# A change to a kernel

A Trainium2 kernel in Tile for eight cores. Each change is traced through the code before it is run; then its result is given, and at the end why.

## The inputs

From the reference program:

~~~python
D_MODEL = 1024
BATCH = 1
SEQ = 1024
DEPTH = 1
CHUNK = 64
Q_BLOCK = 128
RET_HEADS = 4
RET_DK = 128
RET_DV = 256
RET_QK = RET_HEADS * RET_DK
RET_V = RET_HEADS * RET_DV
FOX_HEADS = 8
FOX_DH = 128
FOX_W = FOX_HEADS * FOX_DH
D_FF = (((8 * D_MODEL + 2) // 3 + 255) // 256) * 256
ROPE_THETA = 10000.0
EPS = 1e-6
SPLIT = (RET_QK, RET_QK, RET_V, RET_V, FOX_W, FOX_W, FOX_W, FOX_HEADS, D_MODEL, D_MODEL)
D_IN = 2 * RET_QK + 2 * RET_V + 3 * FOX_W + FOX_HEADS + 2 * D_MODEL
kernel_name = "hybrid_retention_fox_gated_block"
_drawn_inputs = setup_float32
def setup_float32(seed: int = 0) -> dict:
    key = jax.random.key(0)
    ks = jax.random.split(key, 16)
    f32 = jnp.float32
    L, D = DEPTH, D_MODEL
    nrm = lambda k, shape, fan: jax.random.normal(k, shape, f32) * (fan ** -0.5)
    return {
        "x": jax.random.normal(ks[0], (BATCH, SEQ, D), f32),
        "c": jax.random.normal(ks[1], (BATCH, D), f32),
        "ada_w": nrm(ks[2], (L, D, 6 * D), D) * 0.5,
        "ada_b": 0.01 * jax.random.normal(ks[3], (L, 6 * D), f32),
        "norm1_w": 1.0 + 0.01 * jax.random.normal(ks[4], (L, D), f32),
        "w_in": nrm(ks[5], (L, D, D_IN), D),
        "b_f": 1.0 + 3.0 * jax.random.uniform(ks[6], (L, FOX_HEADS), f32),
        "ret_proj": nrm(ks[7], (L, RET_V, D), RET_V),
        "fox_proj": nrm(ks[8], (L, FOX_W, D), FOX_W),
        "w_out": nrm(ks[9], (L, D, D), D),
        "norm2_w": 1.0 + 0.01 * jax.random.normal(ks[10], (L, D), f32),
        "w_gate": nrm(ks[11], (L, D, D_FF), D),
        "w_up": nrm(ks[12], (L, D, D_FF), D),
        "w_down": nrm(ks[13], (L, D_FF, D), D_FF),
        "norm_f_w": 1.0 + 0.01 * jax.random.normal(ks[14], (D,), f32),
    }
def setup_float32(seed=0):
    import zlib
    import numpy as np
    out = dict(_drawn_inputs(seed))
    spreads = {}
    factors = {'ada_b': 5.68, 'norm1_w': 8.0, 'norm2_w': 8.0, 'norm_f_w': 5.761}
    for name, (base, spread) in spreads.items():
        noise = np.random.default_rng([zlib.crc32(name.encode()), seed]).standard_normal(out[name].shape)
        drawn = base * np.exp(spread * noise) if base else spread * noise
        out[name] = __import__('jax').numpy.asarray(drawn.astype(out[name].dtype))
    for name, factor in factors.items():
        out[name] = (out[name] * factor).astype(out[name].dtype)
    return out
def setup_inputs():
    return {k: jnp.asarray(v).astype(jnp.bfloat16) for k, v in setup_float32(0).items()}
~~~

## The kernel

This version passes the check below.

~~~python
import numpy as np
import ml_dtypes
from concourse import mybir
import concourse.bass as bass
from concourse.libnrt import PhysicalAddress, get_dma_mask_from_physical, logical_to_physical_core_id
BF = mybir.dt.bfloat16
F32 = mybir.dt.float32
F16 = mybir.dt.float16
ACTF = mybir.ActivationFunctionType
ALU = mybir.AluOpType
AX = mybir.AxisListType
G = [list(range(8))]
S = 1024
EPS = 1e-6
def input_shard_spec():
    return {
        "c": (None, ("core_a", "core_b", "hbm")),
        "ada_w": (None, ("core_a", "core_b", "hbm"), None),
    }
def _tables():
    bf = ml_dtypes.bfloat16
    pos = np.arange(1024, dtype=np.float64)
    freqs = 10000.0 ** (-np.arange(64, dtype=np.float64) / 64)
    ang = pos[:, None] * freqs[None, :]
    cs = np.stack([np.cos(ang), np.sin(ang)], 0).reshape(2, 8, 128, 64).transpose(2, 0, 1, 3)
    rot = np.zeros((4, 128, 2, 8, 2, 64))
    for c in range(4):
        g = 1.0 - 2.0 ** (-5.0 - c)
        r = np.arange(128)
        rot[c, :, :, :, 0] = cs * (g ** r)[:, None, None, None]
        rot[c, :, :, :, 1] = cs * (g ** (-1.0 * r) * 128 ** -0.5)[:, None, None, None]
    rot = rot.reshape(4, 128, -1).astype(bf)
    p = np.arange(128)
    ident = np.eye(128)
    neg = np.where(p[None, :] > p[:, None], -1e9, 0.0)
    cb = np.concatenate([ident.astype(bf), neg.astype(bf), ident.astype(np.float16).view(bf)], 1)
    triu = (p[:, None] <= p[None, :]).astype(np.float32)
    cf = np.concatenate([triu, np.ones((128, 128)), ident], 1).astype(np.float32)
    masks = np.zeros((8, 128, 128), np.float64)
    dec = np.zeros((8, 128, 12), np.float32)
    for c in range(8):
        g = 1.0 - 2.0 ** (-5.0 - (c // 2))
        j, i = p[:, None], p[None, :]
        same = (i // 64) == (j // 64)
        masks[c] = np.where(j <= i, 1.0, np.where(same, g ** (2.0 * np.maximum(j - i, 0)), 0.0))
        dec[c, :, 0] = g ** p
        dec[c, :, 1] = g ** (-1.0 * p) * 128 ** -0.5
        dec[c, :, 2] = g ** 128.0
        for r in range(8):
            dec[c, :, 4 + r] = 1.0 if r == c else 0.0
    return rot, cb, cf, masks.astype(bf), dec
def kernel(tc, ins, outs):
    nc = tc.nc
    V, A, P, PE, SY = nc.vector, nc.scalar, nc.gpsimd, nc.tensor, nc.sync
    rot_np, cb_np, cf_np, masks_np, dec_np = _tables()
    t_rot = nc.inline_tensor(rot_np, name="t_rot")
    t_cb = nc.inline_tensor(cb_np, name="t_cb")
    t_cf = nc.inline_tensor(cf_np, name="t_cf")
    t_mk = nc.inline_tensor(masks_np, name="t_mk")
    t_dec = nc.inline_tensor(dec_np, name="t_dec")
    w_in = ins["w_in"][0]
    x = ins["x"][0]
    ada_w = ins["ada_w"][0]
    SC = 128 ** -0.5
    SYNC = mybir.DependencyInfo(mybir.DependencyClass.Sync, mybir.DependencyReason.DATA)
    def kp(ap):
        return ap.rearrange("(k p) n -> p k n", p=128)
    def after(inst, other):
        tc.add_manual_dep(inst.ins, other.ins.name, SYNC, reason="order")
    from contextlib import ExitStack
    es = ExitStack()
    with es:
        pp = es.enter_context(tc.sbuf_pool(name="persist", bufs=1))
        wjp = es.enter_context(tc.sbuf_pool(name="proj", bufs=1))
        ep = es.enter_context(tc.sbuf_pool(name="early", bufs=1))
        psA = es.enter_context(tc.psum_pool(name="psA", bufs=6))
        psB = es.enter_context(tc.psum_pool(name="psB", bufs=1))
        phL = ExitStack()
        bp = phL.enter_context(tc.sbuf_pool(name="late", bufs=1))
        tp = phL.enter_context(tc.sbuf_pool(name="latet", bufs=2))
        es.enter_context(tc.manual_schedule())
        cb = pp.tile([128, 384], BF, name="cb")
        ident, negm, id16 = cb[:, 0:128], cb[:, 128:256], cb[:, 256:384].bitcast(F16)
        smallr = pp.tile([64, 128], BF, name="smallr")
        smallc = pp.tile([128, 64], F32, name="smallc")
        modA = pp.tile([128, 16], F32, name="modA")
        modB = pp.tile([128, 32], F32, name="modB")
        a1 = pp.tile([128, 8], F32, name="a1")
        a2 = pp.tile([128, 8], F32, name="a2")
        g1h = pp.tile([128, 8], F32, name="g1h")
        g2b = pp.tile([128, 1024], BF, name="g2b")
        wfb = pp.tile([128, 1024], BF, name="wfb")
        xrT = pp.tile([128, 8, 128], BF, name="xrT")
        yrT = pp.tile([128, 8, 128], BF, name="yrT")
        yfT = pp.tile([128, 8, 128], BF, name="yfT")
        gates = pp.tile([128, 8, 2, 128], BF, name="gates")
        ones_b = pp.tile([128, 128], BF, name="ones_b")
        wgu = {}
        for t in range(2):
            wgu[0, t] = pp.tile([128, 8, 256], BF, name=f"wgu0_{t}")
        wret = wjp.tile([128, 8, 1024], BF, name="wret", offset=0)
        wfox = wjp.tile([128, 8, 1024], BF, name="wfox", offset=16384)
        KB = 1024
        xs = [ep.tile([128, 1024], BF, name=f"xs{b}", offset=b * 2 * KB) for b in range(8)]
        ada1 = ep.tile([128, 2048], BF, name="ada1", offset=16 * KB)
        ada2 = ep.tile([128, 4096], BF, name="ada2", offset=20 * KB)
        wqk = ep.tile([128, 8, 256], BF, name="wqk", offset=28 * KB)
        wv = ep.tile([128, 8, 129], BF, name="wv", offset=32 * KB)
        wr = ep.tile([128, 8, 512], BF, name="wr", offset=36 * KB)
        wgt = ep.tile([128, 8, 256], BF, name="wgt", offset=44 * KB)
        hT = ep.tile([128, 8, 1024], F16, name="hT", offset=48 * KB)
        cf = bp.tile([128, 384], F32, name="cf")
        triu, ones_f, ident_f = cf[:, 0:128], cf[:, 128:256], cf[:, 256:384]
        rot = bp.tile([128, 2, 8, 2, 64], BF, name="rot")
        mk = bp.tile([128, 128], BF, name="mk")
        dec = bp.tile([128, 12], F32, name="dec")
        bfc = bp.tile([128, 1], BF, name="bfc")
        ccol = bp.tile([128, 1], BF, name="ccol")
        xres = wjp.tile([128, 1024], BF, name="xres", offset=40960)
        queue = []
        def load(out, in_, depth=3, gate=None):
            d = SY.dma_start(out=out, in_=in_)
            if len(queue) >= depth:
                after(d, queue[-depth])
            if gate is not None:
                after(d, gate)
            queue.append(d)
            return d
        apid = nc.scalar.partition_id()
        SY.dma_start(out=ccol[:], in_=ins["c"][0].rearrange("(p o) -> p o", o=1))
        SY.dma_start(out=ada1[:, 0:1024], in_=ada_w[:, 0:1024])
        A.dma_start(out=xres[:], in_=x[bass.ds(apid * 128, 128), :])
        A.dma_start(out=ada1[:, 1024:2048], in_=ada_w[:, 1024:2048])
        pid = nc.sync.partition_id()
        pj = pid // 2
        SY.dma_start(out=smallr[0:48, :], in_=ins["ada_b"][0].rearrange("(k p) -> k p", p=128))
        SY.dma_start(out=smallr[48:56, :], in_=ins["norm1_w"][0].rearrange("(k p) -> k p", p=128))
        SY.dma_start(out=smallr[56:64, :], in_=ins["norm2_w"][0].rearrange("(k p) -> k p", p=128))
        SY.dma_start(out=cb[:], in_=t_cb[:, :])
        SY.dma_start(out=xs[0][:], in_=x[0:128, :])
        SY.dma_start(out=xs[1][:], in_=x[128:256, :])
        SY.dma_start(out=xs[2][:], in_=x[256:384, :])
        P.memset(ones_b[:], 1.0)
        I32 = mybir.dt.int32
        def rsqrt(y, v, t):
            V.tensor_scalar(y.bitcast(I32), v.bitcast(I32), -0.5, 1597463007.0, ALU.mult, ALU.add)
            for _ in range(2):
                V.scalar_tensor_tensor(t, y, -0.5, y, ALU.mult, ALU.mult)
                V.tensor_tensor(t, t, v, ALU.mult)
                V.scalar_tensor_tensor(y, t, 1.5, y, ALU.add, ALU.mult)
        def rsqrt16(y, v, t):
            V.tensor_scalar(y.bitcast(I32), v.bitcast(I32), -0.5, 1597463007.0, ALU.mult, ALU.add)
            for c in (-3.0, -12.0):
                V.scalar_tensor_tensor(t, y, v, y, ALU.mult, ALU.mult)
                last = V.scalar_tensor_tensor(y, t, c, y, ALU.add, ALU.mult)
            return last
        rawA = pp.tile([128, 8, 17], F32, name="rawA")
        rawB = pp.tile([128, 8, 32], F32, name="rawB")
        ssa = pp.tile([128, 8, 8], F32, name="ssa")
        ccs = ExitStack()
        cc = ccs.enter_context(tc.collective(replica_groups=G, shared_outs=[rawA[:], rawB[:], ssa[:], yfT[:], gates[:], yrT[:]], sems=6))
        sems = list(cc.sems)
        def exchange(dst, src, pattern, kind):
            r = sems.pop(0)
            cc.remote_dma_broadcast_einops(dst, src, remote_sem=r, **{kind: pattern})
            cc.wait_inc(r, 16, acquire=[dst])
        cth = bp.tile([128, 1], F32, name="cth")
        cact = bp.tile([128, 1], F16, name="cact")
        mineA = bp.tile([128, 17], F32, name="mineA")
        ss = bp.tile([128, 1], F32, name="ss")
        ss2 = bp.tile([128, 1], F32, name="ss2")
        s1 = bp.tile([128, 4], F32, name="s1")
        junkA = wjp.tile([128, 512], BF, name="junkA", offset=43008)
        junkV = wjp.tile([128, 512], BF, name="junkV", offset=44032)
        junk1 = bp.tile([128, 128], BF, name="junk1")
        A.activation(cth[:], ccol[:], ACTF.Tanh, scale=0.5)
        V.tensor_scalar(cth[:], cth[:], 0.5, 0.5, ALU.mult, ALU.add)
        V.tensor_tensor(cact[:], cth[:], ccol[:], ALU.mult)
        psm = psA.tile([128, 32], F32, name="psm", tag="a")
        for t in range(16):
            PE.matmul(psm[:, t:t + 1], lhsT=ada1[:, t * 128:(t + 1) * 128], rhs=cact[:], start=True, stop=True)
        pst = psA.tile([128, 64], BF, name="pst", tag="a")
        PE.transpose(pst[:], smallr[:], ident[0:64, 0:64])
        A.activation(junkA[:], xres[:, 0:512], ACTF.Square, accum_out=ss[:, 0:1])
        V.tensor_tensor_reduce(junkV[:], xres[:, 512:1024], xres[:, 512:1024], 1.0, 0.0, ALU.mult, ALU.add, ss2[:])
        V.tensor_scalar(s1[:, 0:1], ss[:], ss2[:], 1024 * EPS, ALU.add, ALU.add)
        A.copy(smallc[:], pst[:])
        rsqrt16(mineA[:, 16:17], s1[:, 0:1], s1[:, 2:3])
        cpA = V.scalar_tensor_tensor(mineA[:, 0:16], smallc[:, 0:16], 0.125, psm[:, 0:16], ALU.mult, ALU.add)
        exchange(rawA[:], mineA[:], "R p f -> S p R f", "repeat")
        warm = psB.tile([128, 512], F32, name="warm", tag="b")
        for _ in range(5):
            PE.matmul(warm[:], lhsT=ada1[:, 0:128], rhs=ada1[:, 0:512], start=True, stop=True)
        load(xs[3][:], x[384:512, :], gate=cpA, depth=6)
        load(wqk[:, :, 0:128], kp(w_in[:, bass.ds(pid * 128 + 3072, 128)]), depth=6)
        load(wqk[:, :, 128:256], kp(w_in[:, bass.ds(pid * 128 + 4096, 128)]), depth=6)
        for b in (4, 5):
            load(xs[b][:], x[b * 128:(b + 1) * 128, :], depth=6)
        load(wv[:, :, 0:128], kp(w_in[:, bass.ds(pid * 128 + 5120, 128)]), depth=6)
        load(wv[:, :, 128:129], kp(w_in[:, bass.ds(pid + 6144, 1)]), depth=6)
        load(bfc[:], ins["b_f"][0, bass.ds(pid, 1)].partition_broadcast(128), depth=6)
        for b in (6, 7):
            load(xs[b][:], x[b * 128:(b + 1) * 128, :], depth=6)
        load(wr[:, :, 0:128], kp(w_in[:, bass.ds(pj * 128, 128)]), depth=6)
        load(wr[:, :, 128:256], kp(w_in[:, bass.ds(pj * 128 + 512, 128)]), depth=6)
        load(wr[:, :, 256:384], kp(w_in[:, bass.ds(pid * 128 + 2048, 128)]), depth=6)
        load(wr[:, :, 384:512], kp(w_in[:, bass.ds(pid * 128 + 1024, 128)]), depth=6)
        load(cf[:], t_cf[:, :], depth=6)
        load(dec[:], t_dec[bass.ds(pid, 1), :, :].rearrange("a p f -> (a p) f"), depth=6)
        load(rot[:].rearrange("p a b c d -> p (a b c d)"), t_rot[bass.ds(pj, 1), :, :].rearrange("a p f -> (a p) f"), depth=6)
        load(mk[:], t_mk[bass.ds(pid, 1), :, :].rearrange("a p f -> (a p) f"), depth=6)
        load(ada2[:], ada_w[:, 2048:6144], depth=6)
        load(wgt[:], kp(w_in[:, bass.ds(pid * 256 + 6152, 256)]), depth=6)
        load(wfb[:], ins["norm_f_w"][:].partition_broadcast(128))
        for dst, nm in ((wfox, "fox_proj"), (wret, "ret_proj")):
            for i in range(4):
                load(dst[:, 2 * i:2 * i + 2], kp(ins[nm][0][i * 256:(i + 1) * 256, :]))
        pair = {}
        dg = [wjp.tile([128, 128], F16, name=f"dg{b}", offset=32768 + b * 256) for b in range(8)]
        def xscale(i):
            for b in (2 * i, 2 * i + 1):
                (V if b < 2 else P).tensor_scalar(dg[b][:], id16, rawA[:, b, 16:17], 2.0, ALU.mult, ALU.mult)
        xscale(0)
        xscale(1)
        V.tensor_reduce(modA[:], rawA[:, :, 0:16].rearrange("p r f -> p f r"), AX.X, ALU.add)
        V.scalar_tensor_tensor(a1[:], modA[:, 8:16], 1.0, smallc[:, 48:56], ALU.add, ALU.mult)
        def xtrans(i):
            pair[i] = []
            for h4 in range(4):
                ps = psA.tile([128, 2, 256], F32, name="psx", tag="a")
                for k in range(2):
                    for q in range(2):
                        c = (h4 * 2 + k) * 128
                        PE.matmul(ps[:, k, q * 128:(q + 1) * 128], lhsT=xs[2 * i + q][:, c:c + 128], rhs=dg[2 * i + q][:], start=True, stop=True)
                pair[i].append(ps)
        def xevac(i):
            for h4 in (0, 2, 1, 3):
                for k in range(2):
                    c = h4 * 2 + k
                    if h4 % 2 == 0:
                        V.tensor_scalar(hT[:, c, i * 256:(i + 1) * 256], pair[i][h4][:, k], a1[:, c:c + 1], modA[:, c:c + 1], ALU.mult, ALU.add)
                    else:
                        A.activation(hT[:, c, i * 256:(i + 1) * 256], pair[i][h4][:, k], ACTF.Identity, bias=modA[:, c:c + 1], scale=a1[:, c:c + 1])
        fqk = bp.tile([128, 2, 1024], F16, name="fqk")
        qT, kT = fqk[:, 0], fqk[:, 1]
        def qk(i):
            ps = psA.tile([128, 2, 256], F32, name="psq", tag="a")
            for t in range(2):
                for k in range(8):
                    PE.matmul(ps[:, t], lhsT=wqk[:, k, t * 128:(t + 1) * 128], rhs=hT[:, k, i * 256:(i + 1) * 256], start=k == 0, stop=k == 7)
            A.copy(fqk[:, :, i * 256:(i + 1) * 256], ps[:])
        fv = bp.tile([128, 8, 128], BF, name="fv")
        ffc = bp.tile([128, 8], F32, name="ffc")
        def vgemm(i):
            ps = psA.tile([128, 2, 129], F32, name="psv", tag="a")
            for j in range(2):
                b = 2 * i + j
                for k in range(8):
                    PE.matmul(ps[:, j], lhsT=hT[:, k, b * 128:(b + 1) * 128], rhs=wv[:, k], start=k == 0, stop=k == 7)
            V.tensor_scalar(ffc[:, 2 * i:2 * i + 2], ps[:, :, 128], bfc[:], None, ALU.add)
            V.tensor_copy(fv[:, 2 * i:2 * i + 2], ps[:, :, 0:128])
        xtrans(0)
        xevac(0)
        xtrans(1)
        xevac(1)
        qk(0)
        qk(1)
        xscale(2)
        xtrans(2)
        xevac(2)
        vgemm(0)
        vgemm(1)
        xscale(3)
        xtrans(3)
        xevac(3)
        qk(2)
        vgemm(2)
        vgemm(3)
        fa = bp.tile([128, 8], F32, name="fa")
        fb = bp.tile([128, 8], F32, name="fb")
        lf = bp.tile([128, 8], F32, name="lf")
        pre = bp.tile([128, 8], F32, name="pre")
        zer = bp.tile([128, 8], F32, name="zer")
        P.memset(zer[:], 0.0)
        P.memset(pre[:, 0:1], 0.0)
        V.scalar_tensor_tensor(fa[:], ffc[:], -1.0, ffc[:], ALU.mult, ALU.max)
        A.activation(fa[:], fa[:], ACTF.Exp, scale=-1.0)
        A.activation(fb[:], fa[:], ACTF.Ln, bias=1.0)
        V.scalar_tensor_tensor(lf[:], ffc[:], 0.0, fb[:], ALU.min, ALU.subtract)
        V.tensor_tensor_scan(pre[:, 1:8], lf[:, 0:7], zer[:, 0:7], 0.0, ALU.add, ALU.add)
        qk(3)
        nF = bp.tile([128, 8], F32, name="nF")
        NF = bp.tile([128, 1024], F32, name="NF")
        zr = bp.tile([128, 8, 2, 128], BF, name="zr")
        rth = bp.tile([128, 8, 128], BF, name="rth")
        sgl = bp.tile([128, 8, 128], BF, name="sgl")
        rv = bp.tile([128, 8, 128], BF, name="rv")
        def rblock(b):
            ps = psA.tile([128, 512], F32, name="psr", tag="a")
            for k in range(8):
                PE.matmul(ps[:], lhsT=hT[:, k, b * 128:(b + 1) * 128], rhs=wr[:, k], start=k == 0, stop=k == 7)
            A.copy(zr[:, b], ps[:, 0:256])
            A.activation(rth[:, b], ps[:, 256:384], ACTF.Tanh, scale=0.5)
            V.tensor_copy(rv[:, b], ps[:, 384:512])
            V.scalar_tensor_tensor(sgl[:, b], rth[:, b], 1.0, ps[:, 256:384], ALU.add, ALU.mult)
        qr = bp.tile([128, 8, 2, 128], BF, name="qr")
        def rotary(p):
            bs = slice(p * 2, p * 2 + 2)
            u = tp.tile([128, 2, 2, 64], BF, name="rot_u", tag="rot_u")
            co, si = rot[:, 0, bs], rot[:, 1, bs]
            z1, z2 = zr[:, bs, :, 0:64], zr[:, bs, :, 64:128]
            o1, o2 = qr[:, bs, :, 0:64], qr[:, bs, :, 64:128]
            u2 = tp.tile([128, 2, 2, 64], BF, name="rot_u2", tag="rot_u2")
            V.tensor_tensor(u[:], z2, si, ALU.mult)
            V.tensor_tensor(u2[:], z1, si, ALU.mult)
            V.tensor_tensor(o1, z1, co, ALU.mult)
            V.tensor_tensor(o2, z2, co, ALU.mult)
            V.tensor_tensor(o1, o1, u[:], ALU.subtract)
            V.tensor_tensor(o2, o2, u2[:], ALU.add)
        qkT = bp.tile([128, 2, 1024], BF, name="qkT")
        U = [bp.tile([128, 128], F32, name=f"U{i}") for i in range(5)]
        Sbf = bp.tile([128, 8, 128], BF, name="Sbf")
        sT = bp.tile([128, 8, 128], BF, name="sT")
        ob = bp.tile([128, 8, 128], BF, name="ob")
        sso = bp.tile([128, 8], F32, name="sso")
        yrs = zr[:].rearrange("p a b c -> p (a b c)")[:, 0:1024]
        def ret_trans(p):
            ps = psA.tile([128, 2, 256], BF, name="pstr", tag="a")
            for t in range(2):
                for q in range(2):
                    PE.transpose(ps[:, t, q * 128:(q + 1) * 128], qr[:, 2 * p + q, t], ident)
            A.copy(qkT[:, :, p * 256:(p + 1) * 256], ps[:])
        def ret_kv(p):
            ps = psA.tile([128, 2, 128], F32, name="pskv", tag="a")
            n = 2 if p < 3 else 1
            for q in range(n):
                PE.matmul(ps[:, q], lhsT=qr[:, 2 * p + q, 1], rhs=rv[:, 2 * p + q], start=True, stop=True)
            for q in range(n):
                b = 2 * p + q
                if b == 0:
                    V.tensor_copy(U[1][:], ps[:, 0])
                else:
                    V.scalar_tensor_tensor(U[(b + 1) % 5][:], U[b % 5][:], dec[:, 2:3], ps[:, q], ALU.mult, ALU.add)
                P.tensor_scalar(Sbf[:, b + 1], U[(b + 1) % 5][:], dec[:, 2:3], None, ALU.mult)
        def ret_s(p):
            ps = psA.tile([128, 2, 128], F32, name="pss", tag="a")
            for q in range(2):
                c = (2 * p + q) * 128
                PE.matmul(ps[:, q], lhsT=qkT[:, 1, c:c + 128], rhs=qkT[:, 0, c:c + 128], start=True, stop=True)
            V.tensor_tensor(sT[:, 2 * p:2 * p + 2], ps[:], mk[:].unsqueeze(1).to_broadcast([128, 2, 128]), ALU.mult)
        def ret_o(p):
            ps = psA.tile([128, 2, 128], F32, name="pso", tag="a")
            for q in range(2):
                b = 2 * p + q
                PE.matmul(ps[:, q], lhsT=sT[:, b], rhs=rv[:, b], start=True, stop=b == 0)
                if b:
                    PE.matmul(ps[:, q], lhsT=qkT[:, 0, b * 128:(b + 1) * 128], rhs=Sbf[:, b], start=False, stop=True)
            for q in range(2):
                b = 2 * p + q
                A.activation(junk1[:], ps[:, q], ACTF.Square, accum_out=sso[:, b:b + 1])
            V.tensor_tensor(ob[:, 2 * p:2 * p + 2], ps[:], sgl[:, 2 * p:2 * p + 2], ALU.mult)
        yfs = bp.tile([128, 1024], BF, name="yfs")
        st = {}
        def spans(g):
            out, o = [], 0
            for b in g:
                out.append((b, o, (b + 1) * 128))
                o += (b + 1) * 128
            return out
        def scores(g):
            ps = psB.tile([128, 1024], F32, name="psS", tag="b")
            for b, o, n in spans(g):
                for c0 in range(0, n, 512):
                    c1 = min(n, c0 + 512)
                    last = c1 == n
                    PE.matmul(ps[:, o + c0:o + c1], lhsT=qT[:, b * 128:(b + 1) * 128], rhs=kT[:, c0:c1], start=True, stop=not last)
                    if last:
                        PE.matmul(ps[:, o + n - 128:o + n], lhsT=ident, rhs=negm, start=False, stop=True)
            st[g] = ps
        def logits(g):
            l = tp.tile([128, 1024], F32, name="l", tag="l")
            mn = tp.tile([128, 2], F32, name="mn", tag="mn")
            for i, (b, o, n) in enumerate(spans(g)):
                V.tensor_tensor_reduce(l[:, o:o + n], st[g][:, o:o + n], NF[:, 0:n], -SC, 3.0e38, ALU.add, ALU.min, mn[:, i:i + 1])
            st[g] = (l, mn)
        def expo(g):
            l, mn = st[g]
            pb = tp.tile([128, 1024], BF, name="pb", tag="pb")
            sm = tp.tile([128, 2], F32, name="sm", tag="sm")
            for i, (b, o, n) in enumerate(spans(g)):
                A.activation(pb[:, o:o + n], l[:, o:o + n], ACTF.Exp, bias=mn[:, i:i + 1], scale=-1.0, accum_out=sm[:, i:i + 1])
            st[g] = (pb, sm)
        def norm(g):
            pb, sm = st[g]
            V.reciprocal(sm[:, 0:len(g)], sm[:, 0:len(g)])
            for i, (b, o, n) in enumerate(spans(g)):
                V.tensor_scalar(pb[:, o:o + n], pb[:, o:o + n], sm[:, i:i + 1], None, ALU.mult)
        def trans(g, eng):
            n = sum(w for _, _, w in spans(g))
            pb, sm = st[g]
            pt = psA.tile([128, 1024], BF, name="pt", tag="a")
            for c in range(n // 128):
                PE.transpose(pt[:, c * 128:(c + 1) * 128], pb[:, c * 128:(c + 1) * 128], ident)
            ptb = tp.tile([128, 1024], BF, name="ptb", tag="ptb")
            if eng == "V":
                V.tensor_copy(ptb[:, 0:n], pt[:, 0:n])
            else:
                A.copy(ptb[:, 0:n], pt[:, 0:n])
            st[g] = ptb
        def pv(g):
            ptb = st[g]
            lo = min(g)
            po = psA.tile([128, 256], F32, name="po", tag="a")
            for b, o, n in spans(g):
                for c in range(b + 1):
                    PE.matmul(po[:, (b - lo) * 128:(b - lo + 1) * 128], lhsT=fv[:, c], rhs=ptb[:, o + c * 128:o + (c + 1) * 128], start=c == 0, stop=c == b)
            A.copy(yfs[:, lo * 128:(lo + len(g)) * 128], po[:, 0:len(g) * 128])
        gs = bp.tile([128, 2, 1024], BF, name="gs")
        def gate_gemm(t, r0, r1):
            ps = psA.tile([128, 512], F32, name="psg", tag="a")
            for k in range(8):
                PE.matmul(ps[:, 0:r1 - r0], lhsT=wgt[:, k, t * 128:(t + 1) * 128], rhs=hT[:, k, r0:r1], start=k == 0, stop=k == 7)
            return A.activation(gs[:, t, r0:r1], ps[:, 0:r1 - r0], ACTF.Tanh, scale=0.5)
        rblock(0)
        psf = psA.tile([128, 8], F32, name="psf", tag="a")
        PE.matmul(psf[:], lhsT=triu, rhs=lf[:], start=True, stop=False)
        PE.matmul(psf[:], lhsT=ones_f, rhs=pre[:], start=False, stop=True)
        V.tensor_scalar(nF[:], psf[:], -1.0 / SC, None, ALU.mult)
        rblock(1)
        for h2 in range(2):
            ps = psA.tile([128, 512], F32, name="psnf", tag="a")
            for i in range(4):
                b = h2 * 4 + i
                PE.transpose(ps[:, i * 128:(i + 1) * 128], nF[:, b:b + 1].to_broadcast([128, 128]), ident_f)
            (V.tensor_copy, A.copy)[h2](NF[:, h2 * 512:(h2 + 1) * 512], ps[:])
        groups = [(7,), (6,), (5,), (4,), (3,), (2,), (1, 0)]
        scores(groups[0])
        logits(groups[0])
        expo(groups[0])
        psx2 = psA.tile([128, 8, 128], BF, name="psxr", tag="a")
        for k in range(8):
            PE.transpose(psx2[:, k], xres[:, k * 128:(k + 1) * 128], ident)
        V.tensor_copy(xrT[:], psx2[:])
        rblock(2)
        wout = wjp.tile([128, 8, 1024], BF, name="wout", offset=32768)
        for i in range(4):
            load(wout[:, 2 * i:2 * i + 2], kp(ins["w_out"][0][i * 256:(i + 1) * 256, :]))
        def load_gu(n, gate=None):
            j, t = n // 2, n % 2
            if (j, t) not in wgu:
                wgu[j, t] = ep.tile([128, 8, 256], BF, name=f"wgu{j}_{t}", offset=(n - 2) * 4 * KB)
            nm = ("w_gate", "w_up")[t]
            load(wgu[j, t][:], kp(ins[nm][0][:, j * 256:(j + 1) * 256]), gate=gate)
        for n in range(6):
            load_gu(n)
        def slot(i, first, second, third):
            g = groups[i]
            if i < 6:
                scores(groups[i + 1])
            norm(g)
            if i < 6:
                logits(groups[i + 1])
                expo(groups[i + 1])
            for f, *a in first:
                f(*a)
            if i:
                pv(groups[i - 1])
            for f, *a in second:
                f(*a)
            trans(g, "V" if i % 2 else "A")
            for f, *a in third:
                f(*a)
        def ob_trans(h):
            ps = psA.tile([128, 512], BF, name="psyr", tag="a")
            for q in range(4):
                PE.transpose(ps[:, q * 128:(q + 1) * 128], ob[:, h * 4 + q], ident)
            (V.tensor_copy, A.copy)[h](yrs[:, h * 512:(h + 1) * 512], ps[:])
        def modb1():
            psm2 = psA.tile([128, 32], F32, name="psm", tag="a")
            for t in range(32):
                PE.matmul(psm2[:, t:t + 1], lhsT=ada2[:, t * 128:(t + 1) * 128], rhs=cact[:], start=True, stop=True)
            mineB = bp.tile([128, 32], F32, name="mineB")
            V.tensor_copy(mineB[:], psm2[:])
            exchange(rawB[:], mineB[:], "R p f -> S p R f", "repeat")
        gcol = bp.tile([128, 8], BF, name="gcol")
        def modb2():
            V.tensor_reduce(modB[:], rawB[:].rearrange("p r f -> p f r"), AX.X, ALU.add)
            P.tensor_tensor(modB[:], modB[:], smallc[:, 16:48], ALU.add)
            P.tensor_scalar(a2[:], modB[:, 16:24], 1.0, None, ALU.add)
            P.tensor_tensor(a2[:], a2[:], smallc[:, 56:64], ALU.mult)
            P.tensor_scalar(g1h[:], modB[:, 0:8], 0.5, None, ALU.mult)
            P.tensor_copy(gcol[:], modB[:, 24:32])
            P.tensor_scalar(wfb[:], wfb[:], 2.0, None, ALU.mult)
        slot(0, [(rotary, 0), (rblock, 3)], [], [])
        slot(1, [(rotary, 1), (rblock, 4)], [(rblock, 5)], [(modb1,)])
        slot(2, [(rotary, 2), (ret_trans, 0), (ret_kv, 0), (rblock, 6)], [(rblock, 7)], [])
        for n in range(6, 10):
            load_gu(n)
        slot(3, [(rotary, 3), (ret_trans, 1), (ret_kv, 1), (ret_s, 0), (gate_gemm, 1, 0, 512)], [], [(modb2,)])
        slot(4, [(ret_trans, 2), (ret_kv, 2), (ret_s, 1), (ret_o, 0), (gate_gemm, 1, 512, 1024)], [], [])
        slot(5, [(ret_trans, 3), (ret_kv, 3), (ret_s, 2), (ret_o, 1), (gate_gemm, 0, 0, 256)], [(ret_s, 3), (ret_o, 2)], [(ob_trans, 0)])
        slot(6, [(ret_o, 3), (gate_gemm, 0, 256, 512)], [(ob_trans, 1)], [])
        exchange(ssa[:], sso[:], "R p f -> S p R f", "repeat")
        exchange(yrT[:], yrs, "R p (S f) -> S p R f", "rearrange")
        gate_gemm(0, 512, 640)
        pv(groups[6])
        exchange(yfT[:], yfs[:], "R p (S f) -> S p R f", "rearrange")
        last_gate = gate_gemm(0, 640, 1024)
        exchange(gates[:], gs[:], "R p t (S f) -> S p R t f", "rearrange")
        ccs.close()
        pg2 = psB.tile([128, 1024], F32, name="psgb", tag="b")
        for k in range(8):
            PE.matmul(pg2[:, k * 128:(k + 1) * 128], lhsT=gcol[:, k:k + 1].to_broadcast([128, 128]), rhs=ident, start=True, stop=True)
        ssm = bp.tile([128, 8, 8], F32, name="ssm")
        rr = bp.tile([128, 4], F32, name="rr")
        rr2 = bp.tile([128, 4], F32, name="rr2")
        rt = bp.tile([128, 4], F32, name="rt")
        V.tensor_tensor(ssm[:], ssa[:], dec[:, 4:12].unsqueeze(1).to_broadcast([128, 8, 8]), ALU.mult)
        V.tensor_reduce(rr2[:], ssm[:].rearrange("p (h t) f -> p h (t f)", t=2), AX.X, ALU.add)
        V.tensor_scalar(rr2[:], rr2[:], 4.0 / 256, 4.0 * EPS, ALU.mult, ALU.add)
        rsqrt(rr[:], rr2[:], rt[:])
        m2s = [pp.tile([128, 4, 128], F16, name=f"m2_{i}") for i in range(2)]
        gv = gates[:].rearrange("p r t f -> p (r t) f")
        marks = []
        def project(w, src, i):
            ps = psA.tile([128, 4, 128], F32, name="pj", tag="a")
            for n in range(4):
                c = (i * 4 + n) * 128
                for k in range(8):
                    mm = PE.matmul(ps[:, n], lhsT=w[:, k, c:c + 128], rhs=src[:, k], start=k == 0, stop=k == 7)
                    marks.append(mm)
            return ps
        pf = project(wfox, yfT, 0)
        V.scalar_tensor_tensor(m2s[0][:], gv[:, 8:12], 1.0, pf[:], ALU.add, ALU.mult)
        prr = psA.tile([128, 4, 128], F32, name="prr", tag="a")
        for h in range(4):
            PE.transpose(prr[:, h], rr[:, h:h + 1].to_broadcast([128, 128]), ident_f)
        for h in range(4):
            ys = yrT[:, 2 * h:2 * h + 2]
            V.tensor_tensor(ys, ys, prr[:, h].unsqueeze(1).to_broadcast([128, 2, 128]), ALU.mult)
        pf = project(wfox, yfT, 1)
        V.scalar_tensor_tensor(m2s[1][:], gv[:, 12:16], 1.0, pf[:], ALU.add, ALU.mult)
        A.copy(g2b[:], pg2[:])
        phL.close()
        fp = es.enter_context(tc.sbuf_pool(name="ffn2", bufs=1, reuse_waits="tile"))
        ft = es.enter_context(tc.sbuf_pool(name="ffn2t", bufs=2, reuse_waits="tile"))
        for j in (9, 10):
            for t in range(2):
                wgu[j, t] = fp.tile([128, 8, 256], BF, name=f"wgu{j}_{t}")
        wd = [wjp.tile([128, 2, 1024], BF, name=f"wd{i}", offset=i * 4096) for i in range(11)]
        mg = fp.tile([128, 8, 128], F16, name="mg")
        m1s = [fp.tile([128, 4, 128], F16, name=f"m1_{i}") for i in range(2)]
        xa = fp.tile([128, 8, 129], F16, name="xa")
        P.tensor_copy(xa[:, :, 128], modB[:, 8:16])
        for i in range(2):
            pr = project(wret, yrT, i)
            V.scalar_tensor_tensor(m1s[i][:], gv[:, i * 4:i * 4 + 4], 1.0, pr[:], ALU.add, ALU.mult)
            V.tensor_tensor(mg[:, i * 4:i * 4 + 4], m1s[i][:], m2s[i][:], ALU.add)
        for n in range(10, 22):
            load_gu(n, gate=last_gate if n == 10 else None)
        px = psB.tile([128, 8, 128], F32, name="px", tag="b")
        def xout(ks, ns):
            for k in ks:
                for n in ns:
                    PE.matmul(px[:, n], lhsT=wout[:, k, n * 128:(n + 1) * 128], rhs=mg[:, k], start=k == 0 and n % 4 == 0, stop=k == 7, skip_group_check=True)
        xout(range(4), range(8))
        xout(range(4, 8), range(4))
        xout(range(4, 8), range(4, 8))
        for i in range(11):
            load(wd[i][:], kp(ins["w_down"][0][i * 256:(i + 1) * 256, :]))
        x1T = fp.tile([128, 8, 128], F16, name="x1T")
        sqx = fp.tile([128, 8, 128], BF, name="sqx")
        h2T = fp.tile([128, 8, 128], F16, name="h2T")
        act = fp.tile([128, 22, 128], BF, name="act")
        for k in range(8):
            V.scalar_tensor_tensor(x1T[:, k], px[:, k], g1h[:, k:k + 1], xrT[:, k], ALU.mult, ALU.add)
            A.activation(xa[:, k, 0:128], x1T[:, k], ACTF.Copy, scale=a2[:, k:k + 1])
        for i in range(2):
            V.tensor_tensor(sqx[:, i * 4:i * 4 + 4], x1T[:, i * 4:i * 4 + 4], x1T[:, i * 4:i * 4 + 4], ALU.mult)
        raw = []
        pss = None
        for g in range(2):
            pq = [psA.tile([128, 3, 129], F32, name="praw", tag="a") for t in range(2)]
            if g == 0:
                for k in range(8):
                    for t in range(2):
                        for i in range(3):
                            c = (i % 2) * 128
                            PE.matmul(pq[t][:, i], lhsT=wgu[i // 2, t][:, k, c:c + 128], rhs=xa[:, k], start=k == 0 and i == 0, stop=k == 7, skip_group_check=True)
                    if k == 6:
                        pss = psA.tile([128, 128], F32, name="psss", tag="a")
                        for kk in range(8):
                            PE.matmul(pss[:], lhsT=ones_b[:], rhs=sqx[:, kk], start=kk == 0, stop=kk == 7)
            else:
                for t in range(2):
                    for i in range(3):
                        f = 3 + i
                        c = (f % 2) * 128
                        for k in range(8):
                            PE.matmul(pq[t][:, i], lhsT=wgu[f // 2, t][:, k, c:c + 128], rhs=xa[:, k], start=k == 0, stop=k == 7)
            raw.append(pq)
        vB = fp.tile([128, 128], F32, name="vB")
        rB = fp.tile([128, 128], F32, name="rB")
        tB = fp.tile([128, 128], F32, name="tB")
        V.tensor_scalar(vB[:], pss[:], 1.0 / 1024, EPS, ALU.mult, ALU.add)
        rsqrt(rB[:], vB[:], tB[:])
        for k in range(8):
            V.tensor_tensor(h2T[:, k], xa[:, k, 0:128], rB[:], ALU.mult)
            A.activation(h2T[:, k], h2T[:, k], ACTF.Identity, bias=modB[:, 8 + k:9 + k])
        rB3 = rB[:].unsqueeze(1).to_broadcast([128, 3, 128])
        for g in range(2):
            pg, pu = raw[g]
            tg = ft.tile([128, 3, 128], F32, name="tg", tag="tg")
            tu = ft.tile([128, 3, 128], F32, name="tu", tag="tu")
            bg = ft.tile([128, 2, 3], F32, name="bg", tag="bg")
            sg = ft.tile([128, 4, 128], BF, name="sg", tag="sg")
            V.tensor_tensor(tg[:], pg[:, :, 0:128], rB3, ALU.mult)
            V.tensor_copy(bg[:, 0], pg[:, :, 128])
            V.tensor_tensor(tu[:], pu[:, :, 0:128], rB3, ALU.mult)
            V.tensor_copy(bg[:, 1], pu[:, :, 128])
            for i in range(3):
                A.activation(sg[:, i], tg[:, i], ACTF.Silu, bias=bg[:, 0, i:i + 1])
            for i in range(3):
                V.scalar_tensor_tensor(act[:, g * 3 + i], tu[:, i], bg[:, 1, i:i + 1], sg[:, i], ALU.add, ALU.mult)
        every = fp.tile([128, 8, 1024], F16, name="every")
        rfa = fp.tile([128, 8, 1], F32, name="rfa")
        P.memset(every[:].bitcast(F32), 0.0)
        x1 = fp.tile([128, 1024], F16, name="x1")
        for g0 in range(6, 22, 4):
            fs = list(range(g0, g0 + 4))
            pg = psA.tile([128, 4, 128], F32, name="pg", tag="a")
            pu = psA.tile([128, 4, 128], F32, name="pu", tag="a")
            for t, pq in ((0, pg), (1, pu)):
                for i, f in enumerate(fs):
                    c = (f % 2) * 128
                    for k in range(8):
                        PE.matmul(pq[:, i], lhsT=wgu[f // 2, t][:, k, c:c + 128], rhs=h2T[:, k], start=k == 0, stop=k == 7)
            sg = ft.tile([128, 4, 128], BF, name="sg", tag="sg")
            A.activation(sg[:], pg[:], ACTF.Silu)
            V.tensor_tensor(act[:, g0:g0 + 4], sg[:], pu[:], ALU.mult)
            if g0 == 6:
                px1 = psA.tile([128, 1024], F16, name="px1", tag="a")
                for k in range(8):
                    PE.transpose(px1[:, k * 128:(k + 1) * 128], x1T[:, k], id16)
                V.tensor_copy(x1[:], px1[:])
        x2 = ep.tile([128, 1024], F32, name="x2", offset=0)
        x2w = ep.tile([128, 1024], F16, name="x2w", offset=4 * KB)
        fo = [ep.tile([128, 1024], BF, name=f"fo{r}", offset=(8 + 2 * r) * KB) for r in range(8)]
        ssf = fp.tile([128, 4], F32, name="ssf")
        rf = fp.tile([128, 4], F32, name="rf")
        junk = fp.tile([128, 512], BF, name="junk")
        cuts = [(0, 512), (512, 896), (896, 1024)]
        for i, (c0, c1) in enumerate(cuts):
            hs = slice(c0, c1)
            pd = psA.tile([128, 512], F32, name="pd", tag="a")
            for f in range(22):
                PE.matmul(pd[:, 0:c1 - c0], lhsT=act[:, f], rhs=wd[f // 2][:, f % 2, hs], start=f == 0, stop=f == 21)
            V.tensor_tensor(x2[:, hs], pd[:, 0:c1 - c0], g2b[:, hs], ALU.mult)
            V.tensor_tensor(x2[:, hs], x2[:, hs], x1[:, hs], ALU.add)
            A.activation(junk[:, 0:c1 - c0], x2[:, hs], ACTF.Square, accum_out=ssf[:, i:i + 1])
            (P, V, V)[i].tensor_tensor(x2w[:, hs], x2[:, hs], wfb[:, hs], ALU.mult)
            if i == 1:
                V.tensor_scalar(rf[:, 3:4], ssf[:, 0:1], ssf[:, 1:2], 1024 * EPS, ALU.add, ALU.add)
        V.tensor_scalar(rf[:, 1:2], rf[:, 3:4], ssf[:, 2:3], None, ALU.add)
        rsqrt16(rf[:, 0:1], rf[:, 1:2], rf[:, 2:3])
        out = outs[0][0].rearrange("(r p) f -> p r f", p=128)
        V.tensor_scalar(fo[0][:], x2w[:], rf[:, 0:1], None, ALU.mult)
        SY.dma_start(out=out[:, 0], in_=fo[0][:])
        with tc.collective(replica_groups=G, shared_outs=[every[:], rfa[:]], sems=4) as cc:
            for arm in tc.SwitchCoreId([mybir.EngineType.Pool]):
                rank = arm.logical % 8
                first = arm.logical - rank
                phys = [logical_to_physical_core_id(first + q, arm.node_id_4 & 1, trn_type="TRN2") for q in range(8)]
                if rank:
                    pa = PhysicalAddress.from_phys(phys[0])
                    mask = get_dma_mask_from_physical(phys[rank], phys[0])
                    for i, (c0, c1) in enumerate(cuts[:2]):
                        cc.remote_dma(every[:, rank, c0:c1], x2w[:, c0:c1], remote_sem=cc.sems[i], pid=pa.pnc, routing_id=pa.rid, dma_engine_mask=mask)
                else:
                    cc.wait_entry_barrier(synchronizes=[every[:], rfa[:]])
                    n = sum(bin(get_dma_mask_from_physical(phys[q], phys[0])).count("1") for q in range(1, 8))
                    for i, (c0, c1) in enumerate(cuts[:2]):
                        cc.wait_inc(cc.sems[i], n, acquire=[every[:, :, c0:c1]])
            c0, c1 = cuts[2]
            cc.remote_dma_broadcast_einops(every[:, :, c0:c1], x2w[:, c0:c1], remote_sem=cc.sems[2], repeat="R p f -> S p R f")
            cc.wait_inc(cc.sems[2], 16, acquire=[every[:, :, c0:c1]])
            cc.remote_dma_broadcast_einops(rfa[:], rf[:, 0:1], remote_sem=cc.sems[3], repeat="R p f -> S p R f")
            cc.wait_inc(cc.sems[3], 16, acquire=[rfa[:]])
        for r in (1, 2, 4, 3, 5, 7, 6):
            if r in (3, 6):
                A.activation(fo[r][:], every[:, r], ACTF.Copy, scale=rfa[:, r])
            else:
                V.tensor_scalar(fo[r][:], every[:, r], rfa[:, r], None, ALU.mult)
            SY.dma_start(out=out[:, r], in_=fo[r][:])
~~~

## The check

Each version is built for the chip and then run in the instruction-level simulator with its race detector on. The run must end, and the outputs must be finite and agree with the reference within bounds. A version can fail by a data race, a semaphore race, a deadlock, NaN or inf, wrong values, a read of memory that it has not written, or a refusal by the build. The simulator fills memory that was never written with NaN and refuses most reads of bytes that still belong to an earlier tile. Tile gives a tile its slot at its first write; tiles of one tag take their slots in the order in which the code first writes them, while other ready work may be reordered; a deadlock over slots is found when the kernel is built. The race detector takes semaphore waits and drains, with what follows from them, as order. Queue order serves between TensorE's matmuls and transposes, except in the row-tile case below; on another engine it does not order a compute instruction's write after an earlier compute instruction's read, whatever the distance. It also counts as data races, when nothing orders them, two engines on one PSUM bank and 32-partition quadrant, reads included; two matmuls from different row tiles of one tiling mode into one bank and quadrant; and two Pool instructions in which different Q7 cores both read or both write the same 16 partitions, the cores being counted from each operand's start partition. A wait on an engine's compute instruction covers its earlier compute instructions. Most reads of SBUF or PSUM bytes last written under another tensor's name are refused, padding included.

## Change 1, to the kernel above

~~~diff
--- before.py
+++ after.py
@@ -94,6 +94,8 @@
         yrT = pp.tile([128, 8, 128], BF, name="yrT")
         yfT = pp.tile([128, 8, 128], BF, name="yfT")
         gates = pp.tile([128, 8, 2, 128], BF, name="gates")
+        id32 = pp.tile([128, 128], F32, name="id32")
+        ident_f = id32[:]
         ones_b = pp.tile([128, 128], BF, name="ones_b")
         wgu = {}
         for t in range(2):
@@ -109,8 +111,8 @@
         wr = ep.tile([128, 8, 512], BF, name="wr", offset=36 * KB)
         wgt = ep.tile([128, 8, 256], BF, name="wgt", offset=44 * KB)
         hT = ep.tile([128, 8, 1024], F16, name="hT", offset=48 * KB)
-        cf = bp.tile([128, 384], F32, name="cf")
-        triu, ones_f, ident_f = cf[:, 0:128], cf[:, 128:256], cf[:, 256:384]
+        cf = bp.tile([128, 256], F32, name="cf")
+        triu, ones_f = cf[:, 0:128], cf[:, 128:256]
         rot = bp.tile([128, 2, 8, 2, 64], BF, name="rot")
         mk = bp.tile([128, 128], BF, name="mk")
         dec = bp.tile([128, 12], F32, name="dec")
@@ -205,7 +207,8 @@
         load(wr[:, :, 128:256], kp(w_in[:, bass.ds(pj * 128 + 512, 128)]), depth=6)
         load(wr[:, :, 256:384], kp(w_in[:, bass.ds(pid * 128 + 2048, 128)]), depth=6)
         load(wr[:, :, 384:512], kp(w_in[:, bass.ds(pid * 128 + 1024, 128)]), depth=6)
-        load(cf[:], t_cf[:, :], depth=6)
+        load(cf[:], t_cf[:, 0:256], depth=6)
+        load(id32[:], t_cf[:, 256:384], depth=6)
         load(dec[:], t_dec[bass.ds(pid, 1), :, :].rearrange("a p f -> (a p) f"), depth=6)
         load(rot[:].rearrange("p a b c d -> p (a b c d)"), t_rot[bass.ds(pj, 1), :, :].rearrange("a p f -> (a p) f"), depth=6)
         load(mk[:], t_mk[bass.ds(pid, 1), :, :].rearrange("a p f -> (a p) f"), depth=6)
@@ -414,7 +417,7 @@
             for b, o, n in spans(g):
                 for c in range(b + 1):
                     PE.matmul(po[:, (b - lo) * 128:(b - lo + 1) * 128], lhsT=fv[:, c], rhs=ptb[:, o + c * 128:o + (c + 1) * 128], start=c == 0, stop=c == b)
-            A.copy(yfs[:, lo * 128:(lo + len(g)) * 128], po[:, 0:len(g) * 128])
+            (V.tensor_copy if lo == 0 else A.copy)(yfs[:, lo * 128:(lo + len(g)) * 128], po[:, 0:len(g) * 128])
         gs = bp.tile([128, 2, 1024], BF, name="gs")
         def gate_gemm(t, r0, r1):
             ps = psA.tile([128, 512], F32, name="psg", tag="a")
@@ -467,14 +470,14 @@
                 pv(groups[i - 1])
             for f, *a in second:
                 f(*a)
-            trans(g, "V" if i % 2 else "A")
+            trans(g, "V" if i % 2 or i == 6 else "A")
             for f, *a in third:
                 f(*a)
         def ob_trans(h):
             ps = psA.tile([128, 512], BF, name="psyr", tag="a")
             for q in range(4):
                 PE.transpose(ps[:, q * 128:(q + 1) * 128], ob[:, h * 4 + q], ident)
-            (V.tensor_copy, A.copy)[h](yrs[:, h * 512:(h + 1) * 512], ps[:])
+            V.tensor_copy(yrs[:, h * 512:(h + 1) * 512], ps[:])
         def modb1():
             psm2 = psA.tile([128, 32], F32, name="psm", tag="a")
             for t in range(32):
@@ -558,11 +561,11 @@
             V.tensor_tensor(mg[:, i * 4:i * 4 + 4], m1s[i][:], m2s[i][:], ALU.add)
         for n in range(10, 22):
             load_gu(n, gate=last_gate if n == 10 else None)
-        px = psB.tile([128, 8, 128], F32, name="px", tag="b")
+        px = [psA.tile([128, 4, 128], F32, name="px", tag="a") for _ in range(2)]
         def xout(ks, ns):
             for k in ks:
                 for n in ns:
-                    PE.matmul(px[:, n], lhsT=wout[:, k, n * 128:(n + 1) * 128], rhs=mg[:, k], start=k == 0 and n % 4 == 0, stop=k == 7, skip_group_check=True)
+                    PE.matmul(px[n // 4][:, n % 4], lhsT=wout[:, k, n * 128:(n + 1) * 128], rhs=mg[:, k], start=k == 0 and n % 4 == 0, stop=k == 7, skip_group_check=True)
         xout(range(4), range(8))
         xout(range(4, 8), range(4))
         xout(range(4, 8), range(4, 8))
@@ -573,7 +576,7 @@
         h2T = fp.tile([128, 8, 128], F16, name="h2T")
         act = fp.tile([128, 22, 128], BF, name="act")
         for k in range(8):
-            V.scalar_tensor_tensor(x1T[:, k], px[:, k], g1h[:, k:k + 1], xrT[:, k], ALU.mult, ALU.add)
+            V.scalar_tensor_tensor(x1T[:, k], px[k // 4][:, k % 4], g1h[:, k:k + 1], xrT[:, k], ALU.mult, ALU.add)
             A.activation(xa[:, k, 0:128], x1T[:, k], ACTF.Copy, scale=a2[:, k:k + 1])
         for i in range(2):
             V.tensor_tensor(sqx[:, i * 4:i * 4 + 4], x1T[:, i * 4:i * 4 + 4], x1T[:, i * 4:i * 4 + 4], ALU.mult)
@@ -588,25 +591,33 @@
                             c = (i % 2) * 128
                             PE.matmul(pq[t][:, i], lhsT=wgu[i // 2, t][:, k, c:c + 128], rhs=xa[:, k], start=k == 0 and i == 0, stop=k == 7, skip_group_check=True)
                     if k == 6:
-                        pss = psA.tile([128, 128], F32, name="psss", tag="a")
+                        pss = psB.tile([128, 1], F32, name="psss", tag="b")
                         for kk in range(8):
-                            PE.matmul(pss[:], lhsT=ones_b[:], rhs=sqx[:, kk], start=kk == 0, stop=kk == 7)
+                            PE.matmul(pss[:], lhsT=sqx[:, kk], rhs=ones_b[:, 0:1], start=kk == 0, stop=kk == 7)
+                        vB = fp.tile([128, 3], F32, name="vB")
+                        V.tensor_scalar(vB[:, 1:2], pss[:], 1024 * EPS, None, ALU.add)
+                        rsqrt16(vB[:, 0:1], vB[:, 1:2], vB[:, 2:3])
             else:
                 for t in range(2):
+                    if t:
+                        pr = psB.tile([128, 128], F32, name="prb", tag="b")
+                        PE.transpose(pr[:], vB[:, 0:1].to_broadcast([128, 128]), ident_f)
                     for i in range(3):
                         f = 3 + i
                         c = (f % 2) * 128
                         for k in range(8):
                             PE.matmul(pq[t][:, i], lhsT=wgu[f // 2, t][:, k, c:c + 128], rhs=xa[:, k], start=k == 0, stop=k == 7)
             raw.append(pq)
-        vB = fp.tile([128, 128], F32, name="vB")
-        rB = fp.tile([128, 128], F32, name="rB")
-        tB = fp.tile([128, 128], F32, name="tB")
-        V.tensor_scalar(vB[:], pss[:], 1.0 / 1024, EPS, ALU.mult, ALU.add)
-        rsqrt(rB[:], vB[:], tB[:])
-        for k in range(8):
-            V.tensor_tensor(h2T[:, k], xa[:, k, 0:128], rB[:], ALU.mult)
-            A.activation(h2T[:, k], h2T[:, k], ACTF.Identity, bias=modB[:, 8 + k:9 + k])
+        rB = fp.tile([128, 128], F16, name="rB")
+        V.tensor_scalar(rB[:], pr[:], 2.0, None, ALU.mult)
+        for i in range(2):
+            ks = slice(i * 4, i * 4 + 4)
+            V.tensor_tensor(h2T[:, ks], xa[:, ks, 0:128], rB[:].unsqueeze(1).to_broadcast([128, 4, 128]), ALU.mult)
+            for k in range(i * 4, i * 4 + 4):
+                if k % 4 < 3:
+                    V.tensor_scalar(h2T[:, k], h2T[:, k], modB[:, 8 + k:9 + k], None, ALU.add)
+                else:
+                    A.activation(h2T[:, k], h2T[:, k], ACTF.Identity, bias=modB[:, 8 + k:9 + k])
         rB3 = rB[:].unsqueeze(1).to_broadcast([128, 3, 128])
         for g in range(2):
             pg, pu = raw[g]
~~~

### Trace

1. The diff, hunk by hunk.
 - `id32` is added to `persist`, with `ident_f = id32[:]`; `cf` shrinks to 256 columns and its load is split in two.
 - `pv` for `lo == 0` evacuates `yfs` on VectorE.
 - `trans` of slot 6 evacuates `ptb` on VectorE.
 - Both `ob_trans` calls write `yrs` on VectorE.
 - `px` moves from the two-bank `b` slot to two `a` tiles of one bank each; `xout` and the x1T loop are reindexed.
 - `psss` becomes `[128, 1]` on tag `b` with its operands swapped; `rsqrt16` fills `vB[128, 3]`.
 - A new transpose fills `prb` `[128, 128]` on tag `b`.
 - `rB` becomes fp16 from `pr` times 2; the h2T loop is regrouped, six of its eight bias adds moving to VectorE.

2. Identity and space. Does anything read `id32` before it is written? Its writer is `load(id32[:], t_cf[:, 256:384], depth=6)`. The first reader is the NF transpose, issued much later in the code. `_tables` builds `cf` as triu, ones, ident, so columns 256:384 are the identity, fp32 as before. `persist` grows by 512 bytes and `late` shrinks by the same 512. Later, `ffn2` loses two full `[128,128]` fp32 tiles and half of `rB`, 512+500+256 bytes. Neither phase grows. The new transpose comes after `phL.close()`, and `id32` lives in `persist`, which is not closed there, so its bytes still belong to it.

3. Load queue. The extra load adds one entry; with depth 6 each load waits for the one six earlier, always an earlier entry. No wait points forward, so no cycle can start here.

4. `yrs` aliases `zr`: 1024 elements are blocks 0 to 3. `ob_trans(1)` now writes elements 512 to 1023, blocks 2 and 3, on VectorE, and rotary(1) read those blocks on VectorE. Is that write ordered after those reads, given that queue order is not enough? The copy waits for the TensorE transposes of `ob[:, 4..7]`. Those wait for VectorE's `ob` write in `ret_o(2)` and `ret_o(3)`, issued after rotary(1) (slot 1). A wait on a VectorE instruction covers its earlier ones, so the chain V, PE, V orders reads before write. The same chain serves h = 0. ScalarE's older writes of `zr` were waited for by rotary.

5. `yfs` and `ptb`. Group (1,0) has lo = 0 and writes `yfs[:, 0:256]` on VectorE; the other groups write columns 256 to 1023 on ScalarE. The exchange of `yfs[:]` now depends on two producers; Tile tracks each by access, and generates all waits. The slot 6 `ptb` takes the buffer of slot 4, last read by `pv(groups[4])` in slot 5; its release waits for those TensorE reads. PSUM-to-bf16 SBUF copies are legal on VectorE.

6. `px` in `a`. Each tile is 4*128*4 = 2048 bytes, one bank. `xout`, first trips: k=0, n=0 starts `px[0][:, 0]` and clears its bank's bits; n=1..3 have start False, find clear bits and overwrite. n=4 has `n % 4 == 0`, starting `px[1][:, 0]`. Middle: k=4, n=5 adds into `px[1][:, 1]`. Last: k=7, n=7 closes `px[1][:, 3]`. The Trainium skill's PSUM page gives exactly this idiom: first_mm only on the first matmul in a bank and quadrant. Reader k=7 takes `px[1][:, 3]`, matching.

7. Slots of `a`, six. Is there a cycle? In order of first write: px0, px1, g0's two `praw`, g1's two, which makes six. Before these come pf, prr, pf, pr, pr, whose readers are VectorE ops not depending on them. The next tiles, pg and pu of g0=6, need px0 and px1, read by the x1T loop earlier. `px1` (fp16, 2048 bytes) and later ones need `praw` slots, freed by the tg, tu and bg reads, which need `rB`; that depends only on `pr`, transposed during g1 before pg. VectorE issues those reads before any op that consumes pg. No cycle.

8. Slot `b`. The chain is pg2, psss, prb. pg2 is freed by `A.copy(g2b[:], pg2[:])`, issued before. psss is freed by `V.tensor_scalar(vB[:, 1:2], pss[:], ...)`, prb is written by a TensorE op that also needs `vB`, later in that VectorE chain. The psss matmuls wait for `sqx`, made by VectorE after both x1T halves, which need only `xout`. Everything waits backwards. The psss group sits in a bank other than the open `praw` groups, so its start clears nothing of theirs.

9. Values. `lhsT=sqx[:, kk]` is [feature, token] and `rhs=ones_b[:, 0:1]`, so out[token, 0] sums the squares over 8 chunks: ss. `vB[:, 1]` = ss + 1024 EPS. In `rsqrt16`, c = -3 gives -2 times a Newton step; c = -12 then gives 16 times the next: with y = -2n, (4vn²-12)(-2n) = 8n(3-vn²). So `vB[:, 0]` = 16/sqrt(ss+1024 EPS). The wanted factor is 32 over that root; `rB` multiplies by 2. Correct.

10. Transpose. The input `vB[:, 0:1].to_broadcast([128, 128])` has in[token, j] = r[token], so `pr[j, token]` = r[token] on every partition, all 128 columns written, fp32 throughout. `rB` in fp16 is a 2^-11 relative rounding of a factor of ordinary size, since x1 carries x of unit scale.

11. h2T. i=0 multiplies k 0..3, then adds `modB[:, 8+k]` on VectorE for k%4 = 0,1,2 and on ScalarE for 3; i=1 does 4..7. All eight rows get one multiply and one add. Same-engine read after write is unsafe without a semaphore, as the Trainium skill's VectorE page warns; Tile generates that wait. `rB3` broadcasts over 3 with one PSUM input per op, within the limit.

12. Weighing. No fault has appeared. The riskiest new access is the VectorE write of `yrs` over `zr` blocks 2 and 3; the transposes `PE.transpose(ps[:, q * 128:(q + 1) * 128], ob[:, h * 4 + q], ident)` close it. The psA and psB slot order also ends without a cycle, and the factor 16 times 2 is right. The forecast is a pass.

Verdict before the run: it passes the check (chance of passing: 86 in 100).

### Result

The version passed the check.

## Why change 1 passed

A near version deadlocked:

~~~text
concourse.bass_interp.DeadlockException: Deadlock detected!
Core 0, ins I-1273, BassTilePoolBoundary (release boundary of pool late) from kernel.py::544 deadlocked waiting for instruction I-1582, InstMatmult from kernel.py::601 to complete in instruction I-1273
Core 0, ins I-1273, BassTilePoolBoundary (release boundary of pool late) from kernel.py::544 deadlocked waiting for instruction I-3191, BassTileRelease from test.py::544 to start in instruction I-1273
[cut]
~~~

From that version to this one:

~~~diff
--- before.py
+++ after.py
@@ -95,4 +95,6 @@
         yfT = pp.tile([128, 8, 128], BF, name="yfT")
         gates = pp.tile([128, 8, 2, 128], BF, name="gates")
+        id32 = pp.tile([128, 128], F32, name="id32")
+        ident_f = id32[:]
         ones_b = pp.tile([128, 128], BF, name="ones_b")
         wgu = {}
@@ -110,6 +112,6 @@
         wgt = ep.tile([128, 8, 256], BF, name="wgt", offset=44 * KB)
         hT = ep.tile([128, 8, 1024], F16, name="hT", offset=48 * KB)
-        cf = bp.tile([128, 384], F32, name="cf")
-        triu, ones_f, ident_f = cf[:, 0:128], cf[:, 128:256], cf[:, 256:384]
+        cf = bp.tile([128, 256], F32, name="cf")
+        triu, ones_f = cf[:, 0:128], cf[:, 128:256]
         rot = bp.tile([128, 2, 8, 2, 64], BF, name="rot")
         mk = bp.tile([128, 128], BF, name="mk")
@@ -206,5 +208,6 @@
         load(wr[:, :, 256:384], kp(w_in[:, bass.ds(pid * 128 + 2048, 128)]), depth=6)
         load(wr[:, :, 384:512], kp(w_in[:, bass.ds(pid * 128 + 1024, 128)]), depth=6)
-        load(cf[:], t_cf[:, :], depth=6)
+        load(cf[:], t_cf[:, 0:256], depth=6)
+        load(id32[:], t_cf[:, 256:384], depth=6)
         load(dec[:], t_dec[bass.ds(pid, 1), :, :].rearrange("a p f -> (a p) f"), depth=6)
         load(rot[:].rearrange("p a b c d -> p (a b c d)"), t_rot[bass.ds(pj, 1), :, :].rearrange("a p f -> (a p) f"), depth=6)
~~~

The easiest place to break was the new `PE.transpose(pr[:], vB[:, 0:1].to_broadcast([128, 128]), ident_f)`. It is issued after `phL.close()`, which releases the pool `late`.

In the near version `ident_f` was `cf[:, 256:384]`, and `cf` is a tile of `late`. The message shows that pool's release boundary waiting for I-1582, an InstMatmult. That instruction is this transpose: counted from the hunk headers, the near version has `phL.close()` at line 544 and this `PE.transpose` at line 601, and it is the only use of `ident_f` after the close. It also waits for a BassTileRelease, likely that of `cf`.

The transpose itself needs `vB`, a tile of `fp`, which is opened after the close. The return edge is cut from the message. It likely runs through the boundary, which later work and the space of `fp` follow.

The deciding rule comes from the code and the message: the release of a pool waits for every reader of its tiles, so a reader placed after the close and dependent on tiles of a pool opened afterwards on its bytes can close a cycle.

`id32 = pp.tile([128, 128], F32, name="id32")` prevents this. `pp` stays open, and `load(id32[:], t_cf[:, 256:384], depth=6)` writes the same fp32 identity. The remaining `cf` readers, `triu` and `ones_f`, run before the close. The kernel before the change also kept `ident_f` in `late`, but its readers, the NF and `prr` transposes, stood before the close.

On a chip. No chip run of this version is shown, and a pass in the simulator leaves that open.

The trace in hindsight. The forecast was right, and step 2 decided it: the transpose follows `phL.close()` while `id32` lives in `persist`.

False words: step 2, "loses two full [128,128] fp32 tiles": only `tB` goes whole; `vB` stays at 12 bytes, padded to 32, so the sum is 512+480+256. Step 3, "each load waits for the one six earlier": the first six queue entries wait for no earlier entry, and loads from `wfb` on use depth 3. Step 7, "the tg, tu and bg reads, which need `rB`": the `bg` copies do not read `rB`; they only stand after ops that do in VectorE's order. Step 8, "which need only `xout`": the x1T ops also read `g1h` and `xrT`, both written earlier.

The run settles, for this checker, the doubts on `yrs` aliasing, the `a` and `b` slots, and the 16 times 2 scaling.

To carry over. When a change adds a read after a pool is closed, trace each operand, constants and views included, to the pool that owns it. If the closing pool owns one and the reader needs tiles of the pool opened afterwards, the release can deadlock.
